# A change to a kernel

A Trainium2 kernel in Tile for eight cores. Each change is traced through the code before it is run; then its result is given, and at the end why.

## The inputs

From the reference program:

~~~python
D_MODEL = 1024
BATCH = 1
SEQ = 256
DEPTH = 1
MOBA_HEADS = 8
MOBA_HEAD_DIM = 64
MOBA_WIDTH = MOBA_HEADS * MOBA_HEAD_DIM
MOBA_BLOCK = 256
MOBA_TOPK = 3
MOBA_Q_CHUNK = 16
ROPE_THETA = 10000.0
GLA_HEADS = 4
GLA_DK = D_MODEL // 4
GLA_DV = D_MODEL // 2
GLA_HEAD_K = GLA_DK // GLA_HEADS
GLA_HEAD_V = GLA_DV // GLA_HEADS
GLA_GATE_RANK = 16
GLA_GATE_NORM = 16.0
GLA_CHUNK = 64
N_BRANCH = 2
RMS_EPS = 1e-6
NEG_INF = -1e30
IN_SPLITS = (
    MOBA_WIDTH, MOBA_WIDTH, MOBA_WIDTH, MOBA_WIDTH,
    GLA_DK, GLA_DK, GLA_DV, GLA_DV,
    GLA_GATE_RANK,
    D_MODEL, D_MODEL,
)
N_IN = sum(IN_SPLITS)
kernel_name = "hybrid_moba_gla_gated_merge"
_drawn_inputs = setup_float32
def setup_float32(seed: int = 0) -> dict:
    key = jax.random.key(0)
    ks = jax.random.split(key, 11)
    nrm = jax.random.normal
    return {
        "x": nrm(ks[0], (BATCH, SEQ, D_MODEL), jnp.float32),
        "norm_in_g": 1.0 + 0.01 * nrm(ks[1], (DEPTH, D_MODEL), jnp.float32),
        "w_in": nrm(ks[2], (DEPTH, D_MODEL, N_IN), jnp.float32) * D_MODEL ** -0.5,
        "b_merge": 0.01 * nrm(ks[3], (DEPTH, N_BRANCH, D_MODEL), jnp.float32),
        "w_gla_fg2": nrm(ks[4], (DEPTH, GLA_GATE_RANK, GLA_DK), jnp.float32) * GLA_GATE_RANK ** -0.5,
        "b_gla_fg": 0.1 * nrm(ks[5], (DEPTH, GLA_DK), jnp.float32),
        "gla_norm_g": 1.0 + 0.01 * nrm(ks[6], (DEPTH, GLA_HEAD_V), jnp.float32),
        "w_proj_a": nrm(ks[7], (DEPTH, MOBA_WIDTH, D_MODEL), jnp.float32) * MOBA_WIDTH ** -0.5,
        "w_proj_b": nrm(ks[8], (DEPTH, GLA_DV, D_MODEL), jnp.float32) * GLA_DV ** -0.5,
        "w_out": nrm(ks[9], (DEPTH, D_MODEL, D_MODEL), jnp.float32) * D_MODEL ** -0.5,
        "norm_f_g": 1.0 + 0.01 * nrm(ks[10], (D_MODEL,), jnp.float32),
    }
def setup_float32(seed=0):
    import zlib
    import numpy as np
    out = dict(_drawn_inputs(seed))
    spreads = {}
    factors = {'norm_in_g': 8.0,
     'b_merge': 43.487,
     'b_gla_fg': 4.095,
     'gla_norm_g': 60.027,
     'norm_f_g': 34.052}
    for name, (base, spread) in spreads.items():
        noise = np.random.default_rng([zlib.crc32(name.encode()), seed]).standard_normal(out[name].shape)
        drawn = base * np.exp(spread * noise) if base else spread * noise
        out[name] = __import__('jax').numpy.asarray(drawn.astype(out[name].dtype))
    for name, factor in factors.items():
        out[name] = (out[name] * factor).astype(out[name].dtype)
    return out
def setup_inputs():
    return {k: jnp.asarray(v).astype(jnp.bfloat16) for k, v in setup_float32(0).items()}
~~~

## The kernel

This version passes the check below.

~~~python
import ml_dtypes
import numpy as np
import concourse.bass as bass
from concourse import mybir
F32 = mybir.dt.float32
BF = mybir.dt.bfloat16
U16 = mybir.dt.uint16
ACT = mybir.ActivationFunctionType
ALU = mybir.AluOpType
AX = mybir.AxisListType
GROUPS = [list(range(8))]
COLS8 = ("core_a", "core_b", "hbm")
HEAD4 = ("core_a", "core_b")
EMAX = 2.0**115
def input_shard_spec():
    return {
        "w_proj_a": (None, None, COLS8),
        "w_proj_b": (None, None, COLS8),
        "w_out": (None, None, COLS8),
        "b_merge": (None, None, COLS8),
        "w_gla_fg2": (None, None, HEAD4),
        "b_gla_fg": (None, HEAD4),
        "gla_norm_g": (None, "hbm"),
        "norm_f_g": (COLS8,),
    }
def _rope_tables():
    half = 32
    inv = 1.0 / (10000.0 ** (np.arange(half, dtype=np.float64) / half))
    ang = np.arange(256, dtype=np.float64)[None, :] * inv[:, None]
    cos, sin = np.cos(ang), np.sin(ang)
    c = np.concatenate([cos, cos], 0)
    s = np.concatenate([sin, -sin], 0)
    return np.stack([c, s], 1).astype(ml_dtypes.bfloat16)
def kernel(tc, ins, outs):
    nc = tc.nc
    x, out = ins["x"][0], outs[0][0]
    rope = nc.inline_tensor(_rope_tables(), name="rope_tab")
    W = ins["w_in"][0].rearrange("(p k) n -> p k n", k=8)
    V, A, G, PE, SP = nc.vector, nc.scalar, nc.gpsimd, nc.tensor, nc.sync
    mm = PE.matmul
    with (
        tc.sbuf_pool(name="sb", bufs=1) as sb,
        tc.psum_pool(name="ps", bufs=8) as pp,
        tc.manual_schedule(),
    ):
        def ps(shape, dt=F32):
            return pp.tile(shape, dt, tag="ps", name="pst")
        def T(shape, dt, name):
            return sb.tile(shape, dt, name=name)
        OAB = [T([128, 8, 256], BF, f"OAB{j}") for j in range(2)]
        M = T([128, 8, 256], BF, "M")
        F = [T([128, 8, 256], BF, f"F{h}") for h in range(2)]
        SQ = T([128, 8, 2], F32, "SQ")
        xt = [T([128, 1024], BF, f"xt{i}") for i in range(2)]
        g_in = T([128, 8], BF, "g_in")
        w_gf = T([128, 8, 32], BF, "w_gf")
        w_gqk = T([128, 8, 128], BF, "w_gqk")
        w_mqk = T([128, 8, 128], BF, "w_mqk")
        w_gv = T([128, 8, 128], BF, "w_gv")
        w_mv = T([128, 8, 64], BF, "w_mv")
        w_gate = T([128, 8, 128], BF, "w_gate")
        w_ga = T([128, 8, 128], BF, "w_ga")
        w_gb = T([128, 8, 128], BF, "w_gb")
        rt = T([128, 2, 256], BF, "rt")
        cst = T([128, 2, 384], BF, "cst")
        wpab = T([128, 8, 128], BF, "wpab")
        wo = T([128, 8, 128], BF, "wo")
        xres = T([128, 2, 128], BF, "xres")
        wfg = T([128, 64], BF, "wfg")
        bfg = T([128, 64], BF, "bfg")
        gng = T([128, 1], BF, "gng")
        bm = T([128, 2], BF, "bm")
        gf = T([128, 128], BF, "gf")
        V.memset(wfg[:], 0.0)
        V.memset(w_gf[:, :, 16:32], 0.0)
        SP.dma_start(out=xt[0][:], in_=x[0:128, :])
        A.dma_start(out=g_in[:], in_=ins["norm_in_g"][0].rearrange("(p k) -> p k", k=8))
        A.dma_start(out=xt[1][:], in_=x[128:256, :])
        A.dma_start(out=bfg[:], in_=ins["b_gla_fg"][0].partition_broadcast(128))
        A.preload_act_table_set("natural_log_exp_and_others")
        pid = SP.partition_id()
        par = pid % 2
        head = pid // 2
        SP.dma_start(out=w_gf[:, :, 0:16], in_=W[:, :, 3584:3600])
        def wload(tile, specs):
            at = 0
            for off, n in specs:
                SP.dma_start(out=tile[:, :, at : at + n], in_=W[:, :, bass.ds(off, n)])
                at += n
        wload(w_gqk, [(head * 64 + 2048, 64), (head * 64 + 2304, 64)])
        wload(w_mqk, [(pid * 64, 64), (pid * 64 + 512, 64)])
        SP.dma_start(out=rt[0:64], in_=rope[:, :, :])
        wload(w_gate, [(pid * 64 + 1536, 64), (pid * 64 + 3072, 64)])
        wload(w_gv, [(pid * 64 + 2560, 64), (head * 128 + 64 - par * 64 + 2560, 64)])
        wload(w_mv, [(pid * 64 + 1024, 64)])
        SP.dma_start(out=gng[64:128, :], in_=ins["gla_norm_g"][0].rearrange("(p o) -> p o", o=1))
        SP.dma_start(out=bm[:], in_=ins["b_merge"][0].rearrange("b p -> p b"))
        wload(w_gb, [(pid * 128 + 4624, 128)])
        wload(w_ga, [(pid * 128 + 3600, 128)])
        SP.dma_start(out=wpab[0:64], in_=ins["w_proj_a"][0].rearrange("(k p) n -> p k n", p=64))
        SP.dma_start(out=wpab[64:128], in_=ins["w_proj_b"][0].rearrange("(k p) n -> p k n", p=64))
        w_out = ins["w_out"][0].rearrange("(k p) n -> p k n", p=128)
        ones = T([128, 128], BF, "ones")
        ident = T([128, 128], BF, "ident")
        onesf = T([128, 128], F32, "onesf")
        perm = T([128, 128], BF, "perm")
        tri = T([128, 128], BF, "tri")
        zero = T([128, 512], BF, "zero")
        V.memset(zero[:], 0.0)
        G.memset(ones[:], 1.0)
        G.affine_select(out=ident[:], in_=ones[:], pattern=[[-1, 128]], compare_op=ALU.is_equal, fill=0.0, base=0, channel_multiplier=1)
        for g in range(4):
            G.dma_start(out=wfg[32 * g : 32 * g + 16, :], in_=ins["w_gla_fg2"][0])
        V.memset(onesf[:], 1.0)
        epsb = T([128, 1], F32, "epsb")
        V.memset(epsb[:], 1e-6)
        qb_ = T([64, 256], BF, "qb_")
        kb_ = T([64, 256], BF, "kb_")
        V.memset(qb_[:], 0.0)
        V.memset(kb_[:], 0.0)
        Ab = [T([128, 128], BF, f"Ab{t}") for t in range(3)]
        for t in (0, 2):
            V.memset(Ab[t][:], 0.0)
        vm = [T([128, 64], BF, f"vm{i}") for i in range(2)]
        def warm(n, w=512):
            t = ps([128, w])
            for _ in range(n):
                mm(t[:], zero[:, 0:128], zero[:, 0:w], start=True, stop=True, skip_group_check=True)
        warm(5)
        pv = perm[:].rearrange("p (b h i) -> p b h i", b=2, h=2)
        iv = ident[:].rearrange("p (b h i) -> p b h i", b=2, h=2)
        G.tensor_copy(pv[:, :, 0, :], iv[:, :, 1, :])
        G.tensor_copy(pv[:, :, 1, :], iv[:, :, 0, :])
        G.affine_select(out=tri[:], in_=zero[:, 0:128], pattern=[[-1, 128]], compare_op=ALU.is_ge, fill=-1e30, base=0, channel_multiplier=1)
        with tc.collective(replica_groups=GROUPS, shared_outs=[OAB[0][0:64], OAB[1][64:128], M[:], F[0][0:64], F[1][64:128], SQ[:]], sems=6) as cc:
            s1, s2, s3, s4, s5, s6 = cc.sems
            sel = G.affine_select
            cq, ck = cst[:, 0], cst[:, 1]
            mid = T([128, 128], BF, "mid")
            upto = cq[:, 256:384]
            past = ck[:, 256:384]
            def blk(ap, side, w):
                return ap.rearrange("p (n h w) -> p n h w", h=2, w=w)[:, :, side, :]
            def tri3(ap, w):
                return ap.rearrange("p (n w) -> p n w", w=w)
            sel(out=upto, in_=ones[:], pattern=[[1, 128]], compare_op=ALU.is_ge, fill=0.0, base=0, channel_multiplier=-1)
            sel(out=tri3(mid[:], 32), in_=tri3(ones[:], 32), pattern=[[32, 4], [0, 32]], compare_op=ALU.is_ge, fill=0.0, base=15, channel_multiplier=-1)
            G.tensor_tensor(cq[:, 0:128], upto, mid[:], ALU.subtract)
            G.tensor_tensor(ck[:, 0:128], mid[:], upto, ALU.subtract)
            sel(out=past, in_=ones[:], pattern=[[-1, 128]], compare_op=ALU.is_ge, fill=0.0, base=-1, channel_multiplier=1)
            for w, at in ((64, 128), (32, 192)):
                n = 64 // w
                sel(out=tri3(cq[:, at : at + 64], w), in_=blk(upto, 1, w), pattern=[[-2 * w, n], [0, w]], compare_op=ALU.is_ge, fill=0.0, base=-w, channel_multiplier=1)
                sel(out=tri3(ck[:, at : at + 64], w), in_=blk(past, 0, w), pattern=[[2 * w, n], [0, w]], compare_op=ALU.is_ge, fill=0.0, base=w - 1, channel_multiplier=-1)
            hT = T([128, 8, 256], BF, "hT")
            G8 = T([128, 8, 128], BF, "G8")
            ssq = T([128, 2], F32, "ssq")
            rstd = T([128, 2], F32, "rstd")
            lnx = T([128, 2], F32, "lnx")
            junk = T([128, 1024], BF, "junk")
            R = T([128, 256], F32, "R")
            dg = T([128, 2, 128], F32, "dg")
            rb = ps([128, 256])
            gfp = [ps([128, 128]) for _ in range(2)]
            V.tensor_copy(G8[:], g_in[:].unsqueeze(2).to_broadcast([128, 8, 128]))
            for i in range(2):
                xv = xt[i][:].rearrange("t (p k) -> t k p", k=8)
                for h in range(2):
                    tp = ps([128, 4, 128], BF)
                    ks = slice(4 * h, 4 * h + 4)
                    for k in range(4):
                        PE.transpose(tp[:, k, :], xv[:, 4 * h + k, :], ident[:])
                    V.tensor_tensor(hT[:, ks, 128 * i : 128 * i + 128], tp[:], G8[:, ks], ALU.mult)
            A.activation(junk[:], xt[0][:], ACT.Square, accum_out=ssq[:, 0:1])
            A.activation(junk[:], xt[1][:], ACT.Square, accum_out=ssq[:, 1:2])
            A.activation(lnx[:], ssq[:], ACT.Ln, bias=epsb[:], scale=1.0 / 1024)
            A.activation(rstd[:], lnx[:], ACT.Exp, scale=-0.5)
            for i in range(2):
                A.mul(dg[:, i, :], ident[:], rstd[:, i : i + 1])
            gfT = [T([128, 128], BF, f"gfT{i}") for i in range(2)]
            zp = [ps([128, 64]) for _ in range(2)]
            z = T([128, 2, 64], F32, "z")
            for i in range(2):
                for k in range(2):
                    for g in range(4):
                        mm(gfp[i][32 * g : 32 * g + 32, :], w_gf[:, 2 * g + k, :], hT[:, 2 * g + k, 128 * i : 128 * i + 128], start=(k == 0), stop=(k == 1), tile_position=(0, 32 * g), skip_group_check=True)
                V.tensor_copy(gfT[i][:], gfp[i][:])
            for i in range(2):
                mm(zp[i][:], gfT[i][:], wfg[:], start=True, stop=True)
                V.scalar_tensor_tensor(z[:, i], zp[i][:], rstd[:, i : i + 1], bfg[:], ALU.mult, ALU.add)
            def projT(w, n, between=None, at=4):
                t = ps([n, 256])
                for k in range(8):
                    if between and k == at:
                        between()
                    mm(t[:], w[:, k, :], hT[:, k, :], start=(k == 0), stop=(k == 7))
                return t
            def projN1(w, n, i, t=None):
                t = t or ps([128, n])
                for k in range(8):
                    mm(t[:], hT[:, k, 128 * i : 128 * i + 128], w[:, k, :], start=(k == 0), stop=(k == 7))
                return t
            gngf = T([128, 1], F32, "gngf")
            bmf = T([128, 2], F32, "bmf")
            gqkp = ps([128, 256])
            def gqkmm(k0, k1):
                for k in range(k0, k1):
                    mm(gqkp[:], w_gqk[:, k, :], hT[:, k, :], start=(k == 0), stop=(k == 7))
            gqkmm(0, 5)
            for i in range(2):
                mm(rb[:, 128 * i : 128 * i + 128], onesf[:], dg[:, i, :], start=True, stop=True)
            gqkmm(5, 8)
            za = T([128, 2, 64], F32, "za")
            L = T([128, 2, 64], BF, "L")
            V.tensor_scalar(za[:], z[:], -80.0, None, ALU.max)
            A.activation(za[:], za[:], ACT.Exp, scale=-1.0)
            V.tensor_scalar(z[:], z[:], 80.0, 0.0, ALU.add, ALU.min)
            V.tensor_copy(R[:], rb[:])
            A.activation(za[:], za[:], ACT.Ln, bias=1.0)
            G.tensor_copy(rt[64:128], rt[0:64])
            V.tensor_tensor(L[:], z[:], za[:], ALU.subtract)
            gqk = T([128, 256], BF, "gqk")
            V.tensor_tensor(gqk[:], gqkp[:], R[:], ALU.mult)
            mqkp = ps([128, 256])
            mqk = T([128, 256], BF, "mqk")
            def mqkmm(k0, k1):
                for k in range(k0, k1):
                    mm(mqkp[:], w_mqk[:, k, :], hT[:, k, :], start=(k == 0), stop=(k == 7))
            mqkmm(0, 8)
            t12 = T([128, 2, 256], BF, "t12")
            El = T([128, 256], BF, "El")
            Ev = T([128, 384], BF, "Ev")
            Dl = ps([128, 256])
            Dv = ps([128, 384])
            sides = [slice(0, 64), slice(64, 128)]
            for i in range(2):
                for a, pr in enumerate(sides):
                    mm(Dl[pr, 128 * i : 128 * i + 128], L[:, i], cst[:, a, 0:128], start=True, stop=True)
            A.activation(El[:], Dl[:], ACT.Exp, scale=1.0 / 16)
            for i in range(2):
                for a, pr in enumerate(sides):
                    o = Dv[pr, 0:256].rearrange("p (l t w) -> p t l w", l=2, t=2)[:, i]
                    mm(o, L[:, i], cst[:, a, 128:256], start=True, stop=True)
            for a, pr in enumerate(sides):
                mm(Dv[pr, 256:384], L[:, 1 - a], cst[:, a, 256:384], start=True, stop=True)
            A.activation(Ev[:], Dv[:], ACT.Exp, scale=1.0 / 16)
            V.tensor_tensor(mqk[:], mqkp[:], R[:], ALU.mult)
            V.tensor_tensor(t12[:], mqk[:].unsqueeze(1).to_broadcast([128, 2, 256]), rt[:], ALU.mult)
            qkp = ps([128, 256])
            qkr = [T([64, 256], BF, f"qkr{s}") for s in range(2)]
            ql = T([64, 256], BF, "ql")
            kl = T([64, 256], BF, "kl")
            V.tensor_scalar(El[:], El[:], EMAX, 1.0 / EMAX, ALU.min, ALU.max)
            def rotary():
                mm(qkp[:], ident[:], t12[:, 0, :], start=True, stop=False)
                mm(qkp[:], perm[:], t12[:, 1, :], start=False, stop=True)
            gtp = projT(w_gate, 128, rotary, 5)
            Sp = [ps([128, 128 + 128 * i]) for i in range(2)]
            for i in range(2):
                mm(Sp[i][:, 128 * i : 128 * i + 128], ident[:], tri[:], start=True, stop=False, skip_group_check=True)
            gvp = [projN1(w_gv, 128, 0)]
            zg = T([128, 256], F32, "zg")
            eg = T([128, 256], F32, "eg")
            Gt = T([128, 256], F32, "Gt")
            A.mul(qkr[0][:], qkp[sides[0], :], 0.125)
            A.copy(qkr[1][:], qkp[sides[1], :])
            qr, kr = qkr
            qa_ = T([64, 128], BF, "qa_")
            ka_ = T([64, 128], BF, "ka_")
            qc_ = T([64, 128], BF, "qc_")
            kc_ = T([64, 128], BF, "kc_")
            def v4(ap, w, side):
                return ap.rearrange("p (n h w) -> p n h w", h=2, w=w)[:, :, side, :]
            def v3(ap, w):
                return ap.rearrange("p (n w) -> p n w", w=w)
            V.tensor_tensor(v4(qb_[:], 64, 1), v3(Ev[0:64, 0:128], 64), v4(gqk[0:64, :], 64, 1), ALU.mult)
            V.tensor_tensor(v4(kb_[:], 64, 0), v3(Ev[64:128, 0:128], 64), v4(gqk[64:128, :], 64, 0), ALU.mult)
            V.tensor_tensor(ql[:], El[0:64, :], gqk[0:64, :], ALU.mult)
            V.tensor_tensor(kl[:], El[64:128, :], gqk[64:128, :], ALU.mult)
            V.tensor_tensor(v3(qc_[:], 32), v3(Ev[0:64, 128:256], 32), v4(gqk[0:64, :], 32, 1), ALU.mult)
            V.tensor_tensor(v3(kc_[:], 32), v3(Ev[64:128, 128:256], 32), v4(gqk[64:128, :], 32, 0), ALU.mult)
            G.tensor_tensor(qa_[:], Ev[0:64, 256:384], gqk[0:64, 128:256], ALU.mult)
            G.tensor_tensor(ka_[:], Ev[64:128, 256:384], gqk[64:128, 0:128], ALU.mult)
            V.tensor_tensor(zg[:], gtp[:], R[:], ALU.mult)
            A.activation(eg[:], zg[:], ACT.Exp, scale=-1.0)
            G.tensor_scalar(gngf[64:128, :], gng[64:128, :], 64e-6**-0.5, None, ALU.mult)
            G.tensor_copy(bmf[:], bm[:])
            for i in range(2):
                for j in range(i + 1):
                    mm(Sp[i][:, 128 * j : 128 * j + 128], qr[:, 128 * i : 128 * i + 128], kr[:, 128 * j : 128 * j + 128], start=False, stop=(j == i), skip_group_check=True)
            Ap = ps([128, 2, 128])
            Ao = ps([128, 128])
            mm(Ao[:], ka_[:], qa_[:], start=True, stop=True)
            mm(Ap[:, 0, :], kb_[:, 0:128], qb_[:, 0:128], start=True, stop=False, skip_group_check=True)
            mm(Ap[:, 1, :], kb_[:, 128:256], qb_[:, 128:256], start=False, stop=False, skip_group_check=True)
            for t in range(2):
                for j in range(2):
                    c = 32 * (2 * t + j)
                    mm(Ap[64 * j : 64 * j + 32, t, 64 * j + 32 : 64 * j + 64], kc_[:, c : c + 32], qc_[:, c : c + 32], start=False, stop=False, skip_group_check=True)
                for j in range(4):
                    c = 32 * (4 * t + j)
                    mm(Ap[32 * j : 32 * j + 32, t, 32 * j : 32 * j + 32], kl[:, c : c + 32], ql[:, c : c + 32], start=False, stop=(t == 1 and j == 3), skip_group_check=True)
            nmx = [T([128, 1], F32, f"nmx{i}") for i in range(2)]
            lsum = [T([128, 1], F32, f"lsum{i}") for i in range(2)]
            rl = [T([128, 1], F32, f"rl{i}") for i in range(2)]
            Pb = [T([128, 128 + 128 * i], BF, f"Pb{i}") for i in range(2)]
            def pexp(i):
                A.activation(Pb[i][:], Sp[i][:], ACT.Exp, bias=nmx[i][:], accum_out=lsum[i][:])
            gvp.append(projN1(w_gv, 128, 1))
            vg = [T([128, 128], BF, f"vg{i}") for i in range(2)]
            def gvout(i):
                V.tensor_scalar(vg[i][:], gvp[i][:], rstd[:, i : i + 1], None, ALU.mult)
            gvout(0)
            V.tensor_scalar(eg[:], eg[:], 2.0**60, None, ALU.min)
            for i in range(2):
                V.tensor_reduce(nmx[i][:], Sp[i][:], AX.X, ALU.max, negate=True)
            A.copy(Ab[1][:], Ao[:])
            A.activation(eg[:], eg[:], ACT.Ln, bias=1.0)
            for t in (0, 2):
                V.copy_predicated(Ab[t][:], upto.bitcast(U16), Ap[:, t // 2, :])
            pexp(0)
            A.activation(eg[:], eg[:], ACT.Exp, scale=-1.0)
            pexp(1)
            gvout(1)
            G.tensor_tensor(Gt[:], zg[:], eg[:], ALU.mult)
            obp = [ps([128, 128]) for _ in range(2)]
            sq = [T([128, 128], BF, f"sq{i}") for i in range(2)]
            mm(obp[0][:], vg[0][:], Ab[0][:], start=True, stop=True)
            mm(obp[1][:], vg[0][:], Ab[1][:], start=True, stop=False)
            mm(obp[1][:], vg[1][:], Ab[2][:], start=False, stop=True)
            for i in range(2):
                A.activation(sq[i][:], obp[i][:], ACT.Square)
            def pnorm(j):
                V.reciprocal(rl[j][:], lsum[j][:])
                V.tensor_scalar(Pb[j][:], Pb[j][:], rl[j][:], None, ALU.mult)
            pnorm(0)
            pnorm(1)
            zz = [T([128, 256], F32, f"zz{j}") for j in range(2)]
            def sig(j):
                V.tensor_tensor(zz[j][:], gp[j][:], R[:], ALU.mult)
                A.activation(zz[j][:], zz[j][:], ACT.Sigmoid, bias=bmf[:, j : j + 1])
            PT = T([128, 384], BF, "PT")
            lno = [T([128, 128], F32, f"lno{i}") for i in range(2)]
            ro = [T([128, 128], F32, f"ro{i}") for i in range(2)]
            obg = [T([128, 128], F32, f"obg{i}") for i in range(2)]
            oa = T([64, 256], BF, "oa")
            ob = T([128, 256], BF, "ob")
            hi = sides[1]
            mvp = [ps([128, 64]) for _ in range(2)]
            ssp = [ps([128, 128]) for _ in range(2)]
            gp = [None, ps([128, 256])]
            PTp = ps([128, 384], BF)
            oap = ps([64, 256])
            def gb(k0, k1):
                for k in range(k0, k1):
                    mm(gp[1][:], w_gb[:, k, :], hT[:, k, :], start=(k == 0), stop=(k == 7))
            def vmout(i):
                A.mul(vm[i][:], mvp[i][:], rstd[:, i : i + 1])
            projN1(w_mv, 64, 0, mvp[0])
            vmout(0)
            for i in range(2):
                gb(i, i + 1)
                mm(ssp[i][:], ones[:], sq[i][:], start=True, stop=True)
                A.activation(lno[i][hi], ssp[i][hi], ACT.Ln, bias=1.0, scale=1.0 / (128 * 64e-6))
            for j in range(3):
                PE.transpose(PTp[:, 128 * j : 128 * j + 128], (Pb[0][:] if j == 0 else Pb[1][:, 128 * j - 128 : 128 * j]), ident[:])
            projN1(w_mv, 64, 1, mvp[1])
            gb(2, 6)
            for i in range(2):
                A.activation(ro[i][hi], lno[i][hi], ACT.Exp, scale=-0.5)
                V.scalar_tensor_tensor(obg[i][hi], obp[i][0:64, :], gngf[hi], Gt[hi, 128 * i : 128 * i + 128], ALU.mult, ALU.mult)
            vmout(1)
            V.tensor_copy(PT[:], PTp[:])
            for i in range(2):
                V.tensor_tensor(ob[hi, 128 * i : 128 * i + 128], obg[i][hi], ro[i][hi], ALU.mult)
            mm(oap[:], vm[0][:], PT[:, 0:256], start=True, stop=False, skip_group_check=True)
            mm(oap[:, 128:256], vm[1][:], PT[:, 256:384], start=False, stop=True, skip_group_check=True)
            gb(6, 8)
            V.tensor_tensor(oa[:], oap[:], Gt[0:64, :], ALU.mult)
            gp[0] = projT(w_ga, 128)
            A.preload_act_table_set("sigmoid_and_others")
            mg = T([128, 256], BF, "mg")
            fin = T([128, 256], BF, "fin")
            sqf = T([128, 2], F32, "sqf")
            inc2 = cc.remote_dma_broadcast_einops(OAB[1][64:128], ob[64:128, :], remote_sem=s2, repeat="R p t -> S p R t")
            inc1 = cc.remote_dma_broadcast_einops(OAB[0][0:64], oa[:], remote_sem=s1, repeat="R p t -> S p R t")
            for t in (xres[:, 0, 0:1], gf[:, 0:1], wo[:, 0, 0:1]):
                V.memset(t, 0.0)
            SP.dma_start(out=xres[:], in_=x.rearrange("(a p) d -> p a d", p=128)[:, :, bass.ds(pid * 128, 128)])
            SP.dma_start(out=gf[:], in_=ins["norm_f_g"][:].partition_broadcast(128))
            SP.dma_start(out=wo[:], in_=w_out)
            sig(1)
            sig(0)
            A.preload_act_table_set("natural_log_exp_and_others")
            ym = [[T([128, 128], BF, f"ym{j}{i}") for i in range(2)] for j in range(2)]
            for j in (1, 0):
                pr = sides[j]
                cc.wait_inc((s1, s2)[j], (inc1, inc2)[j], acquire=[OAB[j][pr]])
                for i in range(2):
                    tk = slice(128 * i, 128 * i + 128)
                    yp = ps([128, 128])
                    for r in range(8):
                        mm(yp[:], wpab[pr, r, :], OAB[j][pr, r, tk], start=(r == 0), stop=(r == 7))
                    V.tensor_tensor(ym[j][i][:], yp[:], zz[j][:, tk], ALU.mult)
            for i in range(2):
                V.tensor_tensor(mg[:, 128 * i : 128 * i + 128], ym[0][i][:], ym[1][i][:], ALU.add)
            inc3 = cc.remote_dma_broadcast_einops(M[:], mg[:], remote_sem=s3, repeat="R p t -> S p R t")
            cc.wait_inc(s3, inc3, acquire=[M[:]])
            warm(7)
            op = [ps([128, 128]) for _ in range(2)]
            for i in range(2):
                mm(op[i][:], ident[:], xres[:, i], start=True, stop=False)
            for i in range(2):
                for r in range(8):
                    mm(op[i][:], M[:, r, 128 * i : 128 * i + 128], wo[:, r, :], start=False, stop=(r == 7))
                A.activation(junk[:, 0:128], op[i][:], ACT.Square, accum_out=sqf[:, i : i + 1])
                V.tensor_tensor(fin[:, 128 * i : 128 * i + 128], op[i][:], gf[:], ALU.mult)
            inc5 = cc.remote_dma_broadcast_einops(SQ[:], sqf[:], remote_sem=s5, repeat="R p t -> S p R t")
            inc4 = [
                cc.remote_dma_broadcast_einops(F[h][sides[h]], fin[sides[h]], remote_sem=(s4, s6)[h], repeat="R p t -> S p R t")
                for h in range(2)
            ]
            cc.wait_inc(s5, inc5, acquire=[SQ[:]])
            tot = T([128, 2], F32, "tot")
            lnf = T([128, 2], F32, "lnf")
            rf = T([128, 2], F32, "rf")
            V.tensor_reduce(tot[:], SQ[:].rearrange("p r i -> p i r"), AX.X, ALU.add)
            A.activation(lnf[:], tot[:], ACT.Ln, bias=epsb[:], scale=1.0 / 1024)
            A.activation(rf[:], lnf[:], ACT.Exp, scale=-0.5)
            for h, pr in enumerate(sides):
                cc.wait_inc((s4, s6)[h], inc4[h], acquire=[F[h][pr]])
                yo = [T([128, 1024], BF, f"yo{h}{i}") for i in range(2)]
                for i, r0, eng in ((1, 4, A), (0, 0, V), (0, 4, V), (1, 0, V)):
                    src = F[h][pr, r0 : r0 + 4, 128 * i : 128 * i + 128]
                    dst = yo[i][pr, 128 * r0 : 128 * r0 + 512].rearrange("p (r d) -> p r d", r=4)
                    if eng is V:
                        V.tensor_scalar(dst, src, rf[pr, i : i + 1], None, ALU.mult)
                    else:
                        A.mul(dst, src, rf[pr, i : i + 1])
                    if eng is V and (i, r0) != (0, 0):
                        t0 = 128 * i + 64 * h
                        (SP if i else G).dma_start(out=out[t0 : t0 + 64, :], in_=yo[i][pr, :])
~~~

## The check

Each version is built for the chip and then run in the instruction-level simulator with its race detector on. The run must end, and the outputs must be finite and agree with the reference within bounds. A version can fail by a data race, a semaphore race, a deadlock, NaN or inf, wrong values, a read of memory that it has not written, or a refusal by the build. The simulator fills memory that was never written with NaN and refuses most reads of bytes that still belong to an earlier tile. Tile gives a tile its slot at its first write; tiles of one tag take their slots in the order in which the code first writes them, while other ready work may be reordered; a deadlock over slots is found when the kernel is built.

## Change 1, to the kernel above

~~~diff
--- before.py
+++ after.py
@@ -74,14 +74,13 @@
         V.memset(wfg[:], 0.0)
         V.memset(w_gf[:, :, 16:32], 0.0)
         SP.dma_start(out=xt[0][:], in_=x[0:128, :])
-        A.dma_start(out=g_in[:], in_=ins["norm_in_g"][0].rearrange("(p k) -> p k", k=8))
+        G.dma_start(out=g_in[:], in_=ins["norm_in_g"][0].rearrange("(p k) -> p k", k=8))
         A.dma_start(out=xt[1][:], in_=x[128:256, :])
-        A.dma_start(out=bfg[:], in_=ins["b_gla_fg"][0].partition_broadcast(128))
+        A.dma_start(out=w_gf[:, :, 0:16], in_=W[:, :, 3584:3600])
         A.preload_act_table_set("natural_log_exp_and_others")
         pid = SP.partition_id()
         par = pid % 2
         head = pid // 2
-        SP.dma_start(out=w_gf[:, :, 0:16], in_=W[:, :, 3584:3600])
         def wload(tile, specs):
             at = 0
             for off, n in specs:
@@ -93,8 +92,6 @@
         wload(w_gate, [(pid * 64 + 1536, 64), (pid * 64 + 3072, 64)])
         wload(w_gv, [(pid * 64 + 2560, 64), (head * 128 + 64 - par * 64 + 2560, 64)])
         wload(w_mv, [(pid * 64 + 1024, 64)])
-        SP.dma_start(out=gng[64:128, :], in_=ins["gla_norm_g"][0].rearrange("(p o) -> p o", o=1))
-        SP.dma_start(out=bm[:], in_=ins["b_merge"][0].rearrange("b p -> p b"))
         wload(w_gb, [(pid * 128 + 4624, 128)])
         wload(w_ga, [(pid * 128 + 3600, 128)])
         SP.dma_start(out=wpab[0:64], in_=ins["w_proj_a"][0].rearrange("(k p) n -> p k n", p=64))
@@ -111,6 +108,7 @@
         G.affine_select(out=ident[:], in_=ones[:], pattern=[[-1, 128]], compare_op=ALU.is_equal, fill=0.0, base=0, channel_multiplier=1)
         for g in range(4):
             G.dma_start(out=wfg[32 * g : 32 * g + 16, :], in_=ins["w_gla_fg2"][0])
+        G.dma_start(out=bfg[:], in_=ins["b_gla_fg"][0].partition_broadcast(128))
         V.memset(onesf[:], 1.0)
         epsb = T([128, 1], F32, "epsb")
         V.memset(epsb[:], 1e-6)
@@ -258,7 +256,6 @@
             Sp = [ps([128, 128 + 128 * i]) for i in range(2)]
             for i in range(2):
                 mm(Sp[i][:, 128 * i : 128 * i + 128], ident[:], tri[:], start=True, stop=False, skip_group_check=True)
-            gvp = [projN1(w_gv, 128, 0)]
             zg = T([128, 256], F32, "zg")
             eg = T([128, 256], F32, "eg")
             Gt = T([128, 256], F32, "Gt")
@@ -282,7 +279,13 @@
             G.tensor_tensor(qa_[:], Ev[0:64, 256:384], gqk[0:64, 128:256], ALU.mult)
             G.tensor_tensor(ka_[:], Ev[64:128, 256:384], gqk[64:128, 0:128], ALU.mult)
             V.tensor_tensor(zg[:], gtp[:], R[:], ALU.mult)
-            A.activation(eg[:], zg[:], ACT.Exp, scale=-1.0)
+            G.tensor_scalar(gngf[64:128, :], gng[64:128, :], 64e-6**-0.5, None, ALU.mult)
+            G.tensor_copy(bmf[:], bm[:])
+            for i in range(2):
+                for j in range(i + 1):
+                    mm(Sp[i][:, 128 * j : 128 * j + 128], qr[:, 128 * i : 128 * i + 128], kr[:, 128 * j : 128 * j + 128], start=False, stop=(j == i), skip_group_check=True)
+            G.dma_start(out=gng[64:128, :], in_=ins["gla_norm_g"][0].rearrange("(p o) -> p o", o=1))
+            G.dma_start(out=bm[:], in_=ins["b_merge"][0].rearrange("b p -> p b"))
             G.tensor_scalar(gngf[64:128, :], gng[64:128, :], 64e-6**-0.5, None, ALU.mult)
             G.tensor_copy(bmf[:], bm[:])
             for i in range(2):
@@ -306,35 +309,35 @@
             Pb = [T([128, 128 + 128 * i], BF, f"Pb{i}") for i in range(2)]
             def pexp(i):
                 A.activation(Pb[i][:], Sp[i][:], ACT.Exp, bias=nmx[i][:], accum_out=lsum[i][:])
-            gvp.append(projN1(w_gv, 128, 1))
+            gvp = [projN1(w_gv, 128, i) for i in range(2)]
             vg = [T([128, 128], BF, f"vg{i}") for i in range(2)]
             def gvout(i):
                 V.tensor_scalar(vg[i][:], gvp[i][:], rstd[:, i : i + 1], None, ALU.mult)
-            gvout(0)
-            V.tensor_scalar(eg[:], eg[:], 2.0**60, None, ALU.min)
+            A.copy(Ab[1][:], Ao[:])
+            A.activation(eg[:], zg[:], ACT.Exp, scale=-1.0)
             for i in range(2):
                 V.tensor_reduce(nmx[i][:], Sp[i][:], AX.X, ALU.max, negate=True)
-            A.copy(Ab[1][:], Ao[:])
-            A.activation(eg[:], eg[:], ACT.Ln, bias=1.0)
+                pexp(i)
+            G.tensor_scalar(eg[:], eg[:], 2.0**60, None, ALU.min)
             for t in (0, 2):
                 V.copy_predicated(Ab[t][:], upto.bitcast(U16), Ap[:, t // 2, :])
-            pexp(0)
-            A.activation(eg[:], eg[:], ACT.Exp, scale=-1.0)
-            pexp(1)
-            gvout(1)
-            G.tensor_tensor(Gt[:], zg[:], eg[:], ALU.mult)
+            for i in range(2):
+                gvout(i)
+            A.activation(eg[:], eg[:], ACT.Ln, bias=1.0)
             obp = [ps([128, 128]) for _ in range(2)]
             sq = [T([128, 128], BF, f"sq{i}") for i in range(2)]
             mm(obp[0][:], vg[0][:], Ab[0][:], start=True, stop=True)
             mm(obp[1][:], vg[0][:], Ab[1][:], start=True, stop=False)
             mm(obp[1][:], vg[1][:], Ab[2][:], start=False, stop=True)
-            for i in range(2):
-                A.activation(sq[i][:], obp[i][:], ACT.Square)
+            A.activation(sq[0][:], obp[0][:], ACT.Square)
+            A.activation(eg[:], eg[:], ACT.Exp, scale=-1.0)
+            A.activation(sq[1][:], obp[1][:], ACT.Square)
             def pnorm(j):
                 V.reciprocal(rl[j][:], lsum[j][:])
                 V.tensor_scalar(Pb[j][:], Pb[j][:], rl[j][:], None, ALU.mult)
             pnorm(0)
             pnorm(1)
+            V.tensor_tensor(Gt[:], zg[:], eg[:], ALU.mult)
             zz = [T([128, 256], F32, f"zz{j}") for j in range(2)]
             def sig(j):
                 V.tensor_tensor(zz[j][:], gp[j][:], R[:], ALU.mult)
@@ -356,16 +359,15 @@
                     mm(gp[1][:], w_gb[:, k, :], hT[:, k, :], start=(k == 0), stop=(k == 7))
             def vmout(i):
                 A.mul(vm[i][:], mvp[i][:], rstd[:, i : i + 1])
-            projN1(w_mv, 64, 0, mvp[0])
-            vmout(0)
-            for i in range(2):
-                gb(i, i + 1)
+            for i in range(2):
+                projN1(w_mv, 64, i, mvp[i])
                 mm(ssp[i][:], ones[:], sq[i][:], start=True, stop=True)
                 A.activation(lno[i][hi], ssp[i][hi], ACT.Ln, bias=1.0, scale=1.0 / (128 * 64e-6))
+                if i == 0:
+                    vmout(0)
             for j in range(3):
                 PE.transpose(PTp[:, 128 * j : 128 * j + 128], (Pb[0][:] if j == 0 else Pb[1][:, 128 * j - 128 : 128 * j]), ident[:])
-            projN1(w_mv, 64, 1, mvp[1])
-            gb(2, 6)
+            gb(0, 4)
             for i in range(2):
                 A.activation(ro[i][hi], lno[i][hi], ACT.Exp, scale=-0.5)
                 V.scalar_tensor_tensor(obg[i][hi], obp[i][0:64, :], gngf[hi], Gt[hi, 128 * i : 128 * i + 128], ALU.mult, ALU.mult)
@@ -375,7 +377,7 @@
                 V.tensor_tensor(ob[hi, 128 * i : 128 * i + 128], obg[i][hi], ro[i][hi], ALU.mult)
             mm(oap[:], vm[0][:], PT[:, 0:256], start=True, stop=False, skip_group_check=True)
             mm(oap[:, 128:256], vm[1][:], PT[:, 256:384], start=False, stop=True, skip_group_check=True)
-            gb(6, 8)
+            gb(4, 8)
             V.tensor_tensor(oa[:], oap[:], Gt[0:64, :], ALU.mult)
             gp[0] = projT(w_ga, 128)
             A.preload_act_table_set("sigmoid_and_others")
~~~

### Trace

**Step 1, the hunks in order.**
- Hunk 1: the `g_in` load moves from the A queue to the G queue. The `w_gf[:, :, 0:16]` load moves from SP to A. The `bfg` load leaves A.
- Hunk 2: the SP loads of `gng[64:128, :]` and `bm` are removed.
- Hunk 3: the `bfg` load is added on G, after the four `wfg` loads.
- Hunk 4: `gvp = [projN1(w_gv, 128, 0)]` is removed from its place before `zg`. This touches the order of tag "ps".
- Hunk 5: the `eg` Exp on A is removed. Seven lines enter: `gngf` from `gng`, `bmf` from `bm`, the nested loop of matmuls into `Sp`, then G loads of `gng` and `bm`.
- Hunk 6: `gvp` is built for both i together; the `eg` chain, `pexp`, `gvout`, the squares and `Gt` are reordered; the min moves to G and `Gt` moves to V.
- Hunk 7: `mvp`, `ssp` and `vmout` are interleaved per i, and `gb` runs (0, 4).
- Hunk 8: `gb(6, 8)` becomes `gb(4, 8)`.

**Step 2, the moved early loads.** Is each operand loaded before its reader? `G.dma_start(out=g_in[:]...)` precedes `V.tensor_copy(G8[:], g_in[:]...)`. The A load of `w_gf[:, :, 0:16]` follows `V.memset(w_gf[:, :, 16:32], 0.0)` and precedes the `gfp` matmuls; its columns are disjoint from the memset, and its source 3584:3600 is static, so A needs no `pid`. The `bfg` load comes before `V.scalar_tensor_tensor(z[:, i], ...)`. Nothing in these three loads casts or transposes, so each queue may issue them, as the Trainium skill's page "DMA: Bandwidth & Descriptors" lists the features tied to one generator. Writers precede readers in the code, and Tile derives the semaphores.

**Step 3, who writes `gng` before its first read?** The only former writer was `SP.dma_start(out=gng[64:128, :], ...)`, removed in hunk 2. The new writer is `G.dma_start(out=gng[64:128, :], ...)` in hunk 5. The new text around it must be read in full, with the context lines kept. After `V.tensor_tensor(zg[:], gtp[:], R[:], ALU.mult)` the order is:

1. `G.tensor_scalar(gngf[64:128, :], gng[64:128, :], 64e-6**-0.5, None, ALU.mult)`
2. `G.tensor_copy(bmf[:], bm[:])`
3. the i, j loop of matmuls into `Sp`
4. `G.dma_start(out=gng[64:128, :], ...)`
5. `G.dma_start(out=bm[:], ...)`
6. `G.tensor_scalar(gngf[64:128, :], gng[64:128, :], ...)`
7. `G.tensor_copy(bmf[:], bm[:])`
8. the kept `for i in range(2):` line with its body.

Line 1 therefore reads `gng` before any printed line has written it. The header `@@ -282,7 +279,13 @@` agrees with this: three context lines, seven added, three context lines make 13, so items 6 and 7 are the surviving originals and items 1 and 2 are extra copies.

Could some other line write `gng`? A search of the kernel finds the declaration `gng = T([128, 1], BF, "gng")`, the load, and the scale. No memset covers it. `bm` likewise has only its declaration, its load and `G.tensor_copy(bmf[:], bm[:])`. Neither name has a write before item 1 or item 2.

Could Tile move the DMA ahead of the read? Dependencies follow the order in which accesses are traced, so item 4 is a write after read against item 1 and must follow it. The scope also uses `tc.manual_schedule()`. No schedule that keeps the traced dependencies puts the load first. Moreover a tile gets its slot at its first write, and at item 1 `gng` has had none. The access is a read of a tile with no data, on every schedule.

**Step 4, does the second copy hide it?** Items 6 and 7 overwrite `gngf` and `bmf` with proper values afterwards, so the final outputs need not carry NaN from them. That repairs the values only; the read in item 1 still happens, and the check fails on a read of memory that was not written. It comes early, since nothing before it has failed in the printed lines.

**Step 5, the doubled `Sp` loop.** `Sp[i]` opens with `mm(Sp[i][:, 128*i : 128*i+128], ident[:], tri[:], start=True, stop=False, ...)`. For i=0, the inserted loop adds q0·k0 with stop=True, and the kept loop adds q0·k0 again with start=False. The Trainium skill's page "PSUM — Partial Sum Buffer" says a matmul without the first flag accumulates where the bit is set, and that the last flag has no observable effect. So the block becomes tri + 2·q0·k0.

For i=1, j=0, the columns 0:128 were not written by the `tri` matmul, whose start cleared their bits. The first pass overwrites them and the second adds, giving 2·q1·k0; j=1 gives tri + 2·q1·k1. The scores enter `pexp` doubled, so the softmax is sharper than the reference. This is a separate fault that would give finite wrong values, but it is met only when outputs are compared.

**Step 6, the `eg` chain and engines.** The order is now Exp on A, min on G, Ln on A, Exp on A, then `V.tensor_tensor(Gt[:], zg[:], eg[:], ALU.mult)`. `eg` is SBUF, so G may touch it. The sequence of values is unchanged, and `Gt` is still written before `obg` and `oa` read it. `nmx[i]` precedes `pexp(i)` in each trip. This closes by the data flow.

**Step 7, PSUM slots.** Tag "ps" has 8 buffers. Does the late `gvp[0]` create a cycle? First-write order used to be …, `gtp`, `qkp`, `Sp[0]`, `Sp[1]`, `gvp[0]`, `Ao`, `Ap`, `gvp[1]`, `obp`…; now `Ao`, `Ap`, `gvp[0]`, `gvp[1]`. Around the second `gvp`, live tiles are `Sp` (2), `Ap`, `Ao` and `gvp` (2), six in all, with `qkp` and `gtp` read by earlier lines. `obp` takes two more, again reaching eight at most while the older tiles' readers stand ahead. `ssp[0]`, `mvp` and `gp[1]` follow releases of `Ao`, `Sp`, `Ap` and `gvp`, whose last readers are all written earlier. In hunk 7 the first-write order is `mvp[0]`, `ssp[0]`, `mvp[1]`, `ssp[1]`, `PTp`, `gp[1]`, `oap`: seven beside the two `obp`. `mvp[0]` and `ssp[0]` are read by A in the first trip, before the later writes need slots. No cycle shows.

**Step 8, the `gb` ranges.** `gb(0, 4)` starts at k=0 and `gb(4, 8)` stops at k=7, so all eight products are formed once. `sig(1)` follows. Closed.

**Step 9, weighing.** Two faults stand. The read of `gng` (and of `bm`) ahead of its only load is certain on every schedule and is met in the middle of the kernel. The doubled scores appear only in the final comparison. The forecast is a failure by an unwritten read, at `G.tensor_scalar(gngf[64:128, :], gng[64:128, :], ...)`.

Verdict before the run: it reads memory that it has not written, or goes out of bounds (chance of passing: 2 in 100).

### Result

The version read memory that it had not written, or went out of bounds.

~~~text
concourse.bass_interp.WorkerFailure: Worker process crashed during simulation: 1 (exit code 1), 2 (exit code 1), 3 (exit code 1), 4 (exit code 1), 5 (exit code 1), 6 (exit code 1), 7 (exit code 1), 8 (exit code 1)
Worker 1 raised RuntimeError: Attempt to read data for sbuf tensor gng_126 (id: 30) accessed memory that's uninitialized
(The other workers' errors are in this exception's `raised`, and on stderr.)
~~~

## Trying a fix

Step 3 found this fault: its item 1 is the read that the message reports on worker 1 as uninitialized "gng_126 (id: 30)". Item 2 makes the same slip with `bm`, and step 5 found the doubled `Sp` loop. Removing items 1 to 3 mends all three and keeps both loads on G.

~~~diff
--- before.py
+++ after.py
@@ -280,9 +280,4 @@
             G.tensor_tensor(ka_[:], Ev[64:128, 256:384], gqk[64:128, 0:128], ALU.mult)
             V.tensor_tensor(zg[:], gtp[:], R[:], ALU.mult)
-            G.tensor_scalar(gngf[64:128, :], gng[64:128, :], 64e-6**-0.5, None, ALU.mult)
-            G.tensor_copy(bmf[:], bm[:])
-            for i in range(2):
-                for j in range(i + 1):
-                    mm(Sp[i][:, 128 * j : 128 * j + 128], qr[:, 128 * i : 128 * i + 128], kr[:, 128 * j : 128 * j + 128], start=False, stop=(j == i), skip_group_check=True)
             G.dma_start(out=gng[64:128, :], in_=ins["gla_norm_g"][0].rearrange("(p o) -> p o", o=1))
             G.dma_start(out=bm[:], in_=ins["b_merge"][0].rearrange("b p -> p b"))
~~~

Each of `gng` and `bm` is now loaded on G before its single reader, which waits for that load. The kept loop adds each query-key product to `Sp` once, so the second fault that the unwritten read hid goes too. No tile is added, and the count of PSUM tiles in step 7 stays within eight. The remaining risk is an unseen fault in the reordered `eg` chain or in the moved loads, which looks small. Chance of passing: 91 in 100.

The patched version passed the check.

The pass confirms that the single load-then-read order for `gng` and `bm` works, and that the rest of the change holds beside it; the patched version was not run on a chip. The patch cures the fault and gives up only the duplicated lines. The forecast's "stays within eight" fits live tiles: step 7 lists seven beside two `obp`, nine tiles that share eight slots. No run had the doubled `Sp` loop alone.

## Why change 1 failed

The rule, that a read needs an earlier write, comes from the check and the message. Before the change, the SP loads of `gng` and `bm` stood near the start of the kernel, ahead of the only scale and the only `bmf` copy, and that order protected both reads.

On a chip (not run) the first scale would read stale SBUF bytes, but the second scale, after the load, rewrites the same `gngf[64:128, :]`, and `bmf` is likewise rewritten before its readers. By the code this particular read leaves no trace in the output, so here only the checker objects. The doubled `Sp` matmuls in the same added block would harm a chip's values separately.

The trace in hindsight. The forecast of the failure was right, and step 3 decided it by listing the lines that touch `gng` and finding the scale ahead of the load. Step 1 is loose on hunk 7, where only `vmout(0)` enters the loop and `vmout(1)` stays after the `obg` lines. Step 7's counts hold: six live tiles plus two `obp` make eight, and its seven beside the two `obp` make nine tiles for eight slots, which fit because `mvp[0]` and `ssp[0]` are read by A before `oap` is first written. The pass of the patched version, which leaves the first writes of the PSUM tiles in the same order, bears this out. Step 5's second fault, the doubled `Sp` products, is absent from the patched version, which keeps one loop; its effect on values was not run.

To carry over. When a change moves a load later, read the new text in full order, with any lines that the diff repeats, and check that a write of the same bytes still precedes each read of them; a correct second copy of the reader does not excuse the first.
